# A change to a kernel

A Trainium2 kernel in raw Bass. Each change is traced through the code before it is run; then its result is given, and at the end why.

## The inputs

From the reference program:

~~~python
D_MODEL = 2048
BATCH = 1
SEQ = 512
DEPTH = 1
DEC_BATCH = 8
DEC_SEQ = 4
PAST_LEN = 4096
PAGE_SIZE = 128
MIX_A = D_MODEL // 2
MIX_B = D_MODEL - MIX_A
GDN_HEADS = 8
GDN_DK = MIX_A // GDN_HEADS
GDN_DV = MIX_A // GDN_HEADS
QK_W = GDN_HEADS * GDN_DK
QKV_W = 2 * QK_W + GDN_HEADS * GDN_DV
CONV_W = 4
CHUNK = 64
POOL_WINDOWS = (2, 4, 8, 16)
POOL_GROUPS = len(POOL_WINDOWS)
POOL_CH = MIX_B // POOL_GROUPS
POOL_BUF = max(POOL_WINDOWS) - 1
N_MEM = 256
X_HEADS = 4
X_HEAD_DIM = D_MODEL // X_HEADS
EPS = 1e-6
COL_ZA = QKV_W
COL_A = COL_ZA + GDN_HEADS * GDN_DV
COL_B = COL_A + GDN_HEADS
COL_U = COL_B + GDN_HEADS
COL_ZB = COL_U + MIX_B
IN_COLS = COL_ZB + MIX_B
kernel_name = "hymba_gdn_pool_memxattn_step"
_drawn_inputs = setup_inputs
def setup_inputs(seed: int = 0) -> dict:
    key = jax.random.key(seed)
    ks = jax.random.split(key, 26)
    f32 = jnp.float32
    n_l = DEPTH
    def nrm(k, shape, scale):
        return jax.random.normal(k, shape, f32) * scale
    def gain(k, shape):
        return 1.0 + 0.02 * jax.random.normal(k, shape, f32)
    dt = jnp.exp(jax.random.uniform(ks[11], (n_l, GDN_HEADS), f32, math.log(1e-3), math.log(1e-1)))
    dt_bias = dt + jnp.log(-jnp.expm1(-dt))
    a_log = jnp.log(jax.random.uniform(ks[12], (n_l, GDN_HEADS), f32, 1.0, 16.0))
    return {
        "x_prompt": nrm(ks[0], (BATCH, SEQ, D_MODEL), 1.0),
        "x_sample": nrm(ks[1], (DEC_BATCH, DEC_SEQ, D_MODEL), 1.0),
        "mem_prompt": nrm(ks[2], (BATCH, N_MEM, D_MODEL), 1.0),
        "cache_mem_k": nrm(ks[3], (n_l, DEC_BATCH, N_MEM, X_HEADS, X_HEAD_DIM), 1.0),
        "cache_mem_v": nrm(ks[4], (n_l, DEC_BATCH, N_MEM, X_HEADS, X_HEAD_DIM), 1.0),
        "state_delta": nrm(ks[5], (n_l, DEC_BATCH, GDN_HEADS, GDN_DK, GDN_DV), 0.1),
        "state_conv": nrm(ks[6], (n_l, DEC_BATCH, CONV_W - 1, QKV_W), 1.0),
        "state_pool": nrm(ks[7], (n_l, DEC_BATCH, POOL_BUF, MIX_B), 1.0),
        "norm_mix": gain(ks[8], (n_l, D_MODEL)),
        "w_in": nrm(ks[9], (n_l, D_MODEL, IN_COLS), D_MODEL ** -0.5),
        "conv_w": nrm(ks[10], (n_l, CONV_W, QKV_W), CONV_W ** -0.5),
        "a_log": a_log,
        "dt_bias": dt_bias,
        "gdn_norm": gain(ks[13], (n_l, GDN_DV)),
        "pool_w": nrm(ks[14], (n_l, POOL_GROUPS, POOL_CH, POOL_CH), POOL_CH ** -0.5),
        "pool_scale": gain(ks[15], (n_l, MIX_B)),
        "w_out": nrm(ks[16], (n_l, D_MODEL, D_MODEL), D_MODEL ** -0.5),
        "norm_mem": gain(ks[17], (n_l, D_MODEL)),
        "norm_cross": gain(ks[18], (n_l, D_MODEL)),
        "w_cq": nrm(ks[19], (n_l, D_MODEL, D_MODEL), D_MODEL ** -0.5),
        "w_ck": nrm(ks[20], (n_l, D_MODEL, D_MODEL), D_MODEL ** -0.5),
        "w_cv": nrm(ks[21], (n_l, D_MODEL, D_MODEL), D_MODEL ** -0.5),
        "w_co": nrm(ks[22], (n_l, D_MODEL, D_MODEL), D_MODEL ** -0.5),
        "norm_final": gain(ks[23], (D_MODEL,)),
    }
def setup_inputs(seed=0):
    import zlib
    import numpy as np
    out = dict(_drawn_inputs(seed))
    spreads = {}
    factors = {'gdn_norm': 7.543,
     'pool_scale': 8.0,
     'norm_mem': 2.824,
     'norm_cross': 8.0,
     'norm_final': 2.868}
    for name, (base, spread) in spreads.items():
        noise = np.random.default_rng([zlib.crc32(name.encode()), seed]).standard_normal(out[name].shape)
        drawn = base * np.exp(spread * noise) if base else spread * noise
        out[name] = jnp.asarray(drawn.astype(out[name].dtype))
    for name, factor in factors.items():
        out[name] = (out[name] * factor).astype(out[name].dtype)
    return out
~~~

## The kernel

This version passes the check below. Parts that the changes do not touch are left out, as marked.

~~~python
from contextlib import ExitStack
import numpy as np
import concourse.bass as bass
from concourse import mybir
F32 = mybir.dt.float32
F32R = mybir.dt.float32r
ALU = mybir.AluOpType
ACT = mybir.ActivationFunctionType
AX_X = mybir.AxisListType.X
P = 128
D = 2048
KT = D // P
# ... lines 13 to 17 left out
HEADS = 8
# ... lines 19 to 23 left out
NQKV = QKV // P
# ... lines 25 to 27 left out
WINDOWS = (2, 4, 8, 16)
NG = 4
BUF = 15
EPS = 1e-6
# ... lines 32 to 37 stand in the diff
USEG = BUF + NT
# ... lines 39 to 53 stand in the diff
NGAIN = 73
NCONV = 4 * NQKV
def constants():
    c = np.zeros((P, NCONST_ALL), np.float32)
# ... lines 58 to 60 left out
    c[:, C_ID:C_ID + P] = np.eye(P)
    c[:, C_ONE:C_ONE + P] = 1
    c[:, C_INCL:C_INCL + P] = i >= j
    for n in range(L0, LEVELS):
        c[:, C_LEV + (n - L0) * P:C_LEV + (n - L0 + 1) * P] = level(1 << n, j, i)
    c[:, C_SUB:C_SUB + P] = -1.0 * ((i // BLK == j // BLK) & (i > j))
    c[:, C_BLK:C_BLK + P] = i // BLK == j // BLK
    c[:, C_E16:C_E16 + BLK] = j % BLK == np.arange(BLK)[None, :]
# ... lines 69 to 72 left out
    for g, w in enumerate(WINDOWS):
        c[:, C_INV + 16 * g:C_INV + 16 * g + 16] = 1.0 / np.minimum(w, np.arange(16) + 1)
    c[:, C_EPS] = EPS
    c[:, C_LNQ] = -0.5 * np.log(P)
# ... lines 77 to 83 left out
def build(nc, t):
    with ExitStack() as ctx:
# ... lines 86 to 88 left out
        def put(name, shape, dtype, at):
            return nc.alloc_sbuf_tensor_at(name, [P] + list(shape), dtype, offset=ARENA + 4 * at)
        def area(start, end):
            pos = [start]
            def take(name, shape, dtype=F32):
                n = int(np.prod(shape))
                o = put(name, shape, dtype, pos[0])
                pos[0] += -(-n // 8) * 8
                assert pos[0] <= end, (name, pos[0], end)
                return o
            take.pos = pos
# ... lines 100 to 102 left out
        M_A = M_HIGH + 2 * D
# ... lines 104 to 106 left out
        raw = [put(f"w_raw{i}", [KT, P], F32, M_RAW + i * D) for i in range(4)]
        low = [put(f"w_low{i}", [KT, P], F32R, M_RAW + i * D) for i in range(4)]
        high = [put(f"w_high{i}", [KT, P], F32R, M_HIGH + i * D) for i in range(2)]
        raw_wide = [put(f"w_raw_wide{i}", [KW, 512], F32, M_RAW + i * D) for i in range(4)]
        low_wide = [put(f"w_low_wide{i}", [KW, 512], F32R, M_RAW + i * D) for i in range(4)]
        high_wide = [put(f"w_high_wide{i}", [KW, 512], F32R, M_HIGH + i * D) for i in range(2)]
        a_hi = put("a_hi", [KT, TOK], F32R, M_A)
        a_lo = put("a_lo", [KT, TOK], F32R, M_A + KT * TOK)
        keep = area(M_C, M_END)
        cst = keep("cst", [NCONST])
# ... lines 117 to 120 left out
        M_W = keep.pos[0]
# ... lines 122 to 124 left out
        ident = cst[:, C_ID:C_ID + P]
        ones = cst[:, C_ONE:C_ONE + P]
        eps_col = cst[:, C_EPS:C_EPS + 1]
        pj = ctx.enter_context(nc.psum_tensor("pj", [P, 4, 512], F32))
        dk = ctx.enter_context(nc.psum_tensor("dk", [P, 4, 512], F32))
        xT_d = nc.dram_tensor("xT_scratch", [KT, P, TOK], F32, kind="Internal").ap()
        x2T_d = nc.dram_tensor("x2T_scratch", [KT, P, TOK], F32, kind="Internal").ap()
        kT_d = nc.dram_tensor("kT_scratch", [KT, P, MEM], F32, kind="Internal").ap()
        row_d = nc.dram_tensor("row_scratch", [2, HEADS, TOK], F32, kind="Internal").ap()
        def at_least(eng, s, v):
            if not (isinstance(v, int) and v <= 0):
                if isinstance(s, Reused):
                    eng.wait_ge(s.sem, s.at(v))
                else:
                    eng.wait_ge(s, v)
# ... lines 140 to 144 left out
        STAGES = ("mem", "head", "pool", "out", "cq", "co")
        FIRST = {"mem": 0, "head": 8, "pool": 16, "out": 20, "cq": 24, "co": 28}
        COUNT = {"mem": 8, "head": 8, "pool": 4, "out": 4, "cq": 4, "co": 4}
        w_in, w_out, w_cq, w_ck, w_cv, w_co = (t[n].rearrange("o (k p) n -> p (o k) n", p=P)
                                               for n in ("w_in", "w_out", "w_cq", "w_ck", "w_cv", "w_co"))
        def source(stage, j, q, v=False):
            if stage == "mem":
# ... lines 152 to 157 left out
        def load_ahead(sp, stage, j, q, v=False):
            n = FIRST[stage] + j
            if q == 0:
                src = source(stage, j, 3, v)
            elif isinstance(j, int) and j + 1 == COUNT[stage]:
                if stage == "co":
                    return
                src = source(STAGES[STAGES.index(stage) + 1], 0, q - 1)
            else:
                src = source(stage, j + 1, q - 1, v or (isinstance(j, int) and j == 3))
            at_least(sp, tile_done, 4 * n + q)
            wide = stage == "mem" and not (j + 1 == COUNT[stage] and q > 0)
            dst = (raw_wide if wide else raw)[(q + 3) % 4]
            sp.dma_start(dst[:], src).then_inc(w_loaded[(q + 3) % 4], 16)
        def is_mem(n):
            return isinstance(n, int) and n < FIRST["head"]
        def cast_high(act, stage, j, q):
            n = FIRST[stage] + j + q // 4
            q = q % 4
            if isinstance(n, int) and 4 * n >= NTILE:
                return
            act.wait_ge(w_loaded[q], 16 * n + 16)
            at_least(act, tile_done, 4 * n + q - 1)
            hi, w = (high_wide, raw_wide) if is_mem(n) else (high, raw)
            act.activation(hi[q % 2][:], w[q][:], ACT.Copy).then_inc(hi_cast, 1)
# ... lines 183 to 190 left out
        def multiply(pe, stage, j, q, xh, xl, n_tok=TOK, steps=None):
            w = 4 * (FIRST[stage] + j) + q
            steps = steps or {}
            pe.wait_ge(lo_split, w + 1)
            at_least(pe, pj_read, 4 * FIRST["head"] - 4 if is_first(j) and stage == "head" and q == 0 else w - 1)
            parts = [(0, HALF), (HALF, HALF)] if n_tok == TOK else [(0, n_tok)]
            for k in range(KT):
# ... lines 198 to 203 left out
                for step in steps.get(k, ()):
# ... lines 205 to 211 left out
        hm_hi = put("hm_hi", [KT, MEM], F32R, M_B)
        hm_lo = put("hm_lo", [KT, MEM], F32R, M_B + KT * MEM)
        vrow = put("vrow", [2, P], F32, M_A)
        scrow = put("scrow", [QKV], F32, M_W)
        sct = put("sct", [3, HEADS, NB, 3], F32, M_END - 3 * HEADS * NB * 3)
        take = area(M_W, M_END - 576)
        xin = [take(f"xin{i}", [D]) for i in range(2)]
        xst = take("xst", [D])
        xsm = put("xsm", [D], F32, M_A + KT * TOK)
# ... lines 221 to 223 left out
        const_loaded, vec_loaded, vec_turned, vec_ready = (sem(n) for n in (
            "const_loaded", "vec_loaded", "vec_turned", "vec_ready"))
# ... lines 226 to 236 left out
        def x_stats(act, n, src, rows):
# ... lines 238 to 244 left out
            act.activation(xs[0:rows, :], src[0:rows, :], ACT.Square,
                           accum_out=stat[0:rows, o:o + 1]).then_inc(squared, 1)
            act.wait_ge(squared, n + 1)
            if n == 0:
                act.wait_ge(const_loaded, 16)
            act.activation(stat[0:rows, o + 1:o + 2], stat[0:rows, o:o + 1], ACT.Sqrt, scale=1.0 / D,
                           bias=eps_col[0:rows, :]).then_inc(rooted, 1)
        def x_scale(dve, n, src, rows):
# ... lines 253 to 256 left out
            dve.tensor_scalar(xs[0:rows, :], src[0:rows, :], stat[0:rows, o + 2:o + 3], None, ALU.mult).then_inc(x_scaled, 1)
        def x_turn(pe, src, c, slot, part, rows):
            at_least(pe, x_bank, c - 1)
            for m in range(4):
                k = 4 * part + m
                mm = pe.transpose(dk[:, slot % 3, m * rows:(m + 1) * rows], src[0:rows, k * P:(k + 1) * P],
# ... lines 263 to 276 left out
                                             gain[:, g0 + k:g0 + k + 1], hi[:, k, bass.ds(lo, rows)].bitcast(F32),
                                             ALU.mult, ALU.subtract)
            a.then_inc(x_bank, 1)
        def x_block(j):
# ... lines 281 to 295 stand in the diff
            for j in range(MEM_GROUPS):
                for q in range(4):
                    load_ahead(sp, "mem", j, q, j >= KEY_GROUPS)
                    if q == 1 and j > 0:
# ... lines 300 to 314 left out
                    if q == 0 and j == 6:
                        sp.wait_ge(x_scaled, 7)
                        sp.wait_ge(x_turned, 44)
                        sp.dma_start(scrow[0:24, :], t["state_conv"].rearrange("o b j n -> (o b j) n")).then_inc(vec_loaded, 16)
# ... lines 319 to 323 left out
        def multiply_mem(pe, j, q, steps):
# ... lines 325 to 329 left out
            for wt, xs in ((high_wide[q % 2], (hm_hi, hm_lo)), (low_wide[q], (hm_hi,))):
                if len(xs) == 1:
                    pe.wait_ge(lo_split, w + 1)
                for k in range(KW):
                    for x in xs:
# ... lines 335 to 339 left out
                        for step in steps.get(u, ()):
                            step(pe)
                        u += 1
        def pe_mem(pe):
            pe.wait_ge(const_loaded, 16)
            pe.wait_ge(vec_loaded, 16 * 7)
            pe.transpose(dk[:, 3, 0:NGAIN], vrow[0:NGAIN, 0, :], ident[0:NGAIN, 0:NGAIN])
            pe.transpose(dk[:, 3, P:P + NCONV], vrow[0:NCONV, 1, :], ident[0:NCONV, 0:NCONV]).then_inc(vec_turned, 1)
            def turn_mem(c):
                def step(pe):
                    if c < 2:
                        pe.wait_ge(x_scaled, c + 1)
                    x_turn(pe, (xst, xsm)[c % 2], c, c, c // 2, P)
                return step
# ... lines 354 to 371 left out
            def turn_conv(pe):
                pe.wait_ge(vec_loaded, 16 * 8)
                pe.wait_ge(x_bank, 48)
                for k in range(NQKV):
                    mm = pe.transpose(dk[:, k // 16, (k % 16) * 24:(k % 16) * 24 + 24], scrow[0:24, k * P:(k + 1) * P],
                                      ident[0:24, 0:24])
# ... lines 378 to 390 stand in the diff
                        steps[6] = [turn_keys(j - 1, q - 1)]
                    if j == 7 and q == 0:
                        steps[6] = [turn_conv]
                    multiply_mem(pe, j, q, steps)
        def take_natural(eng, g, m):
            eng.wait_ge(tile_done, 4 * g + 4)
            at_least(eng, mst_stored, 16 * g)
            if 0 < g <= KEY_GROUPS:
                eng.wait_ge(m_turned, 2 * g)
            o, i = mst[:, m, :], pj[:, 2 * (g % 2) + m, :]
            a = eng.tensor_copy(o, i) if m else eng.activation(o, i, ACT.Copy)
# ... lines 402 to 407 stand in the diff
            def take_mem(c):
                x_take_high(act, c, c, c // 2, hm_hi, (c % 2) * P, P, G_MEM)
            take_mem(0)
            take_mem(1)
# ... lines 412 to 421 stand in the diff
                        g, i = j - 1, q - 1
                        act.wait_ge(m_turned, 2 * g + i + 1)
                        at_least(act, kts_stored, 16 * g)
# ... lines 425 to 427 left out
                    if 1 <= j <= 5 and q > 1:
                        for b in (2 * q, 2 * q + 1):
                            x_take_high(act, 8 * j + b, b + 2, b % 4, a_hi, j * P - P, x_block(j), G_MIX)
        def dve_mem(dve):
# ... lines 432 to 434 left out
            dve.tensor_copy(convw[:].rearrange("p j g h -> p (j g h)"), dk[:, 3, P:P + NCONV]).then_inc(vec_ready, 1)
            dve.wait_ge(vec_ready, 1)
            x_scale(dve, 1, xin[1], P)
            def take_mem(c):
                x_take_low(dve, c, c, c // 2, hm_hi, hm_lo, (c % 2) * P, P, G_MEM)
            take_mem(0)
            take_mem(1)
# ... lines 442 to 451 stand in the diff
                        rows = x_block(j)
                        for b in (2 * q, 2 * q + 1):
                            if b < 4:
# ... lines 455 to 459 left out
                            else:
                                x_take_low(dve, 4 * j + b, b + 2, b % 4, a_hi, a_lo, j * P - P, rows, G_MIX)
# ... lines 462 to 476 left out
        comp = low_area("comp", [CH + 1, BLK])
        xs = low_area("xs", [CH + 1, BLK])
        xt = low_area("xt", [CH + 1, BLK])
        take = area(M_DELTA, M_ROWS)
# ... lines 481 to 483 left out
        betab = take("betab", [TOK])
        dd = take("dd", [2, TOK])
        at_ = take("at", [CH, P])
# ... lines 487 to 494 stand in the diff
        take = area(M_B + 10 * TOK, M_B + 16 * TOK)
        s0 = take("s0", [NB, P])
        zraw = take("zraw", [TOK])
# ... lines 498 to 504 left out
        mixo = put("mixo", [KT, TOK], F32, M_B)
# ... lines 506 to 511 left out
        incl = cst[:, C_INCL:C_INCL + P]
        lev = lambda l: cst[:, C_LEV + (l - L0) * P:C_LEV + (l - L0 + 1) * P]
        by_block = lambda x: x.rearrange("p (a i) -> p a i", i=BLK)
        S_ = slice(0, NS)
        def per_chunk(x):
            return x.unsqueeze(1).to_broadcast([P, CH, P])
# ... lines 518 to 530 left out
        masked, comp_ready, own_ready, rep_done, sub_step = (
            sem(n) for n in ("masked", "comp_ready", "own_ready", "rep_done", "sub_step"))
        NLEV = LEVELS - L0
        NSUB = 2 * (BLK - 1) + 1
# ... lines 535 to 543 left out
        vx = put("vx", [NB, P], F32, M_DELTA + 6 * TOK)
        def sample3(x):
            return x[:, SEQ:TOK].rearrange("p (b t) -> p b t", b=NB)
        take = area(M_W + 4096, M_W + 8192)
# ... lines 548 to 551 left out
        take = area(M_B, M_B + 10 * TOK)
        r_x, r_e, r_w, r_l, r_g, r_h = (take(f"r_{n}", [TOK]) for n in "xewlgh")
        r_beta, r_egl, r_nb = (take(f"r_{n}", [TOK]) for n in ("beta", "egl", "nb"))
        head_col = put("head_col", [4], F32, M_W + 8192 - 8)
        ab_loaded, ab_zero, ab_ready, ab_high, ab_low, ab_done, rowa, rowd, col_turned, cols_ready = (sem(n) for n in (
            "ab_loaded", "ab_zero", "ab_ready", "ab_high", "ab_low", "ab_done", "rowa", "rowd", "col_turned",
            "cols_ready"))
        H_ = slice(0, HEADS)
        def sp_rows(sp, q):
            if q is None:
                sp.wait_ge(x_turned, 48)
                sp.wait_ge(xts_stored, 80)
                with nc.allow_non_contiguous_dma(reason="16 columns"):
                    sp.dma_start(ab_raw[:], w_in[:, :, COL_A:COL_A + 16]).then_inc(ab_loaded, 16)
                    sp.dma_start(head_col[H_, 0:1], t["dt_bias"].rearrange("o h -> h o")).then_inc(ab_loaded, 16)
                    sp.dma_start(head_col[H_, 1:2], t["a_log"].rearrange("o h -> h o")).then_inc(ab_loaded, 16)
            if q == 3:
                sp.wait_ge(row_ready, 1)
                sp.dma_start(row_d[0], r_g[H_, :]).then_inc(row_stored, 16)
                sp.dma_start(row_d[1], r_beta[H_, :]).then_inc(row_stored, 16)
        def pool_rows(pool):
            pool.wait_ge(x_turned, 48)
            pool.wait_ge(vec_turned, 2)
# ... lines 575 to 581 stand in the diff
            pe.wait_ge(ab_low, 1)
            pe.wait_ge(vec_ready, 2)
            for k in range(KT):
                for m, (wt, x) in enumerate(((ab_hi, a_hi), (ab_hi, a_lo), (ab_lo, a_hi))):
                    for b in range(2):
                        mm = pe.matmul(dk[0:64, b, 0:HALF], wt[:, k, :], x[:, k, b * HALF:(b + 1) * HALF],
                                       start=(k == 0 and m == 0), stop=(k == KT - 1 and m == 2))
            mm.then_inc(ab_done, 1)
        def act_rows(act, q):
# ... lines 591 to 613 left out
        def dve_rows(dve, q):
# ... lines 615 to 621 left out
            if q == 1:
# ... lines 623 to 634 left out
                src, dst = g, u
                for s in (1, 2, 4, 8, 16, 32, 64, 128):
                    if s < 128:
                        a, b = (r[:, 0:SEQ].rearrange("p (c n) -> p c n", c=CH) for r in (src, dst))
                        dve.tensor_copy(b[:, :, 0:s], a[:, :, 0:s])
                        dve.tensor_tensor(b[:, :, s:P], a[:, :, s:P], a[:, :, 0:P - s], ALU.add)
                    else:
                        dve.tensor_copy(dst[:, 0:SEQ], src[:, 0:SEQ])
                    a, b = (r[:, SEQ:TOK].rearrange("p (c n) -> p c n", c=NB) for r in (src, dst))
# ... lines 644 to 648 left out
                    src, dst = dst, src
                a, b = (r[H_, 0:SEQ].rearrange("p (c n) -> p c n", c=CH) for r in (r_g, r_egl))
                dve.tensor_tensor(b, a[:, :, P - 1:P].to_broadcast([HEADS, CH, P]), a, ALU.subtract)
                a, b = (r[H_, SEQ:TOK].rearrange("p (c n) -> p c n", c=NB) for r in (r_g, r_egl))
                step(dve.tensor_tensor(b, a[:, :, NT - 1:NT].to_broadcast([HEADS, NB, NT]), a, ALU.subtract))
                assert rd[0] == ROWD_GC
# ... lines 655 to 663 left out
        def pe_cols(pe):
# ... lines 665 to 728 left out
        def act_delta(act, n, q, cast, rows, late_take=lambda: None):
# ... lines 730 to 732 left out
            if q == 0:
# ... lines 734 to 753 left out
                act.activation(rn[:, TOK:2 * TOK], rn[:, TOK:2 * TOK], ACT.Exp, scale=-0.5,
                               bias=cst[:, C_LNQ:C_LNQ + 1]).then_inc(rn_done, 1)
# ... lines 756 to 772 left out
            if q == 3:
# ... lines 774 to 778 left out
                act.activation(sqo[:, SEQ:TOK], os_, ACT.Square).then_inc(o_squared, 1)
                act.wait_ge(osum_done, n + 1)
                act.activation(halves(rno), dk[:, 0:2, 0:HALF], ACT.Ln, scale=1.0 / P, bias=eps_col).then_inc(oln_done, 1)
                act.wait_ge(oln_done, n + 1)
# ... lines 783 to 793 stand in the diff
        def start_columns(eng):
            eng.tensor_copy(xs[:], cst[:, C_E16:C_E16 + BLK].unsqueeze(1).to_broadcast([P, CH + 1, BLK])).then_inc(sub_step, 1)
        def dve_delta(dve, n, q, split, conv):
# ... lines 797 to 814 left out
            if q == 1:
# ... lines 816 to 820 left out
                dve.wait_ge(lt_ready, n + 1)
                dve.tensor_tensor(uu, lt[:], per_chunk(cst[:, C_SUB:C_SUB + P]), ALU.mult)
                dve.tensor_tensor(us[S_, :], lts[S_, :], cst[S_, C_SSUB:C_SSUB + NS], ALU.mult).then_inc(masked, 1)
                dve.wait_ge(masked, n + 1)
# ... lines 825 to 833 stand in the diff
                dve.tensor_tensor(kd, dk[:, 3, :].rearrange("p (c n) -> p c n", c=CH),
                                  hc[:, 2, 0:4].unsqueeze(2).to_broadcast([P, CH, P]), ALU.mult)
                dve.tensor_scalar(kds[S_, :], dk[S_, 2, P:2 * P], hc[S_, 2, 4:5], None, ALU.mult).then_inc(kd_ready, 1)
                start_columns(dve)
                split()
                dve.wait_ge(rep_done, n + 1)
# ... lines 840 to 842 left out
                dve.tensor_tensor(vb, dk[:, 3, :].rearrange("p (c n) -> p c n", c=CH),
                                  hc[:, 1, 0:4].unsqueeze(2).to_broadcast([P, CH, P]), ALU.mult).then_inc(vb_ready, 1)
# ... lines 845 to 856 left out
            if q == 3:
# ... lines 858 to 890 left out
                g = gain[:, G_GDN:G_GDN + 1]
# ... lines 892 to 894 left out
        def spread(dve, n):
            dve.wait_ge(sub_step, NSUB * n + NSUB)
            dve.tensor_tensor(uu.rearrange("p c (a i) -> p c a i", i=BLK), xs[:, 0:CH, :].unsqueeze(2).to_broadcast([P, CH, P // BLK, BLK]),
                              by_block(cst[:, C_BLK:C_BLK + P]).unsqueeze(1).to_broadcast([P, CH, P // BLK, BLK]), ALU.mult)
            dve.tensor_tensor(by_block(us[S_, :]), xs[S_, CH, :].unsqueeze(1).to_broadcast([NS, NS // BLK, BLK]),
                              by_block(cst[S_, C_BLK:C_BLK + NS]), ALU.mult).then_inc(u_ready, 1)
# ... lines 901 to 909 left out
        def pool_delta(pool, n, q, old, last=lambda: None):
            if q != 2:
                last()
            if q == 0:
# ... lines 914 to 920 left out
                pool.tensor_tensor(ds_[S_, :], ds_[S_, :], cst[S_, C_SINCL:C_SINCL + NS], ALU.mult).then_inc(dmi_ready, 1)
# ... lines 922 to 933 left out
            if q == 3:
                pool.wait_ge(ksq_done, n + 1)
                pool.wait_ge(s0_loaded, 16 * n + 16)
                pool.tensor_tensor(s0[:], s0[:], sample3(gcb[:])[:, :, NT - 1:NT].to_broadcast([P, NB, P]),
                                   ALU.mult).then_inc(s0_scaled, 1)
                pool.wait_ge(vns_ready, n + 1)
                pool.tensor_tensor(vx[S_, :, :], vns[S_, :].unsqueeze(1).to_broadcast([NS, NB, P]),
                                   cst[S_, C_BM:C_BM + NB].unsqueeze(2).to_broadcast([NS, NB, P]), ALU.mult).then_inc(vx_ready, 1)
                pool.wait_ge(rno_ready, n + 1)
                pool.tensor_tensor(rno, rno, zs[:], ALU.mult).then_inc(rz_ready, 1)
        def pe_delta(n):
# ... lines 945 to 963 left out
            def replicate(pe):
                pe.wait_ge(own_ready, n + 1)
                pe.wait_ge(at_ready, n + 1)
# ... lines 967 to 974 stand in the diff
                for c in range(CH):
                    mm = pe.transpose(chunk(dk[:, 3], c), chunk(vs, c), ident)
                mm.then_inc(v_turned, 1)
# ... lines 978 to 1073 left out
        def delta_steps(n):
            steps = [{}, {}, {}, {}]
            for (q, k), f in zip(PLACE, pe_delta(n)):
                steps[q].setdefault(k, []).append(f)
            return steps
        def sp_delta(sp, n, q):
            if q == 0:
# ... lines 1081 to 1083 left out
                for i, o in enumerate((gcb, betab)):
                    sp.dma_start(o[:], row_d[i, bass.ds(n, 1), :].to_broadcast([P, TOK])).then_inc(row_loaded, 16)
# ... lines 1086 to 1092 left out
        def loop_heads(eng, body, peel_last=False):
            body(0)
            body(1)
            with eng.Fori(2, HEADS - 1 if peel_last else HEADS) as h:
# ... lines 1097 to 1099 left out
        def is_first(h):
            return isinstance(h, int) and h == 0
        def sp_heads(sp):
            def body(h):
                for q in range(4):
                    load_ahead(sp, "head", h, q)
                    if is_first(h):
# ... lines 1107 to 1115 left out
                    if q == 3 and not is_first(h):
                        sp_delta_out(sp, h - 1)
            loop_heads(sp, body, True)
        def act_heads(act):
            def body(h):
                for q in range(4):
                    def cast():
                        cast_high(act, "head", h, q + 1)
# ... lines 1124 to 1126 left out
                    if is_first(h):
# ... lines 1128 to 1136 left out
                    if is_first(h) or q != 1:
# ... lines 1138 to 1142 left out
        def dve_heads(dve):
            def body(h):
                for q in range(4):
# ... lines 1146 to 1150 left out
                    if is_first(h):
# ... lines 1152 to 1162 left out
        def pool_heads(pool):
            pool_rows(pool)
            def body(h):
                for q in range(4):
# ... lines 1167 to 1169 left out
                    if is_first(h):
                        last()
                    if is_first(h) and q == 3:
# ... lines 1173 to 1176 left out
                    if is_first(h):
                        old()
                    else:
                        pool_delta(pool, h - 1, q, old, last)
# ... lines 1181 to 1187 stand in the diff
                    at_least(pe, st_ready, (3 * h, 0, 3 * h + 1, 3 * h + 2)[q])
                    multiply(pe, "head", h, q, tokens(a_hi), tokens(a_lo), TOK, steps[q])
            loop_heads(pe, body)
        take = area(M_W, M_DELTA)
# ... lines 1192 to 1195 left out
        take = area(M_DELTA, M_HIMIX)
        pw = take("pw", [2, 2, P])
        take = area(M_ROWS, M_END)
# ... lines 1199 to 1201 left out
        mix_hi = put("mix_hi", [KT, TOK], F32R, M_HIMIX)
        mix_lo = put("mix_lo", [KT, TOK], F32R, M_B)
# ... lines 1204 to 1209 left out
        def sp_pool(sp):
            def body(g):
                first = is_first(g)
# ... lines 1213 to 1233 left out
            for g in range(NG):
# ... lines 1235 to 1241 left out
        def act_pool(act):
            def body(g):
                first = is_first(g)
                for q in range(4):
                    if not first:
                        cast_high(act, "pool", g, q + 1)
# ... lines 1248 to 1250 left out
                    if first:
# ... lines 1252 to 1254 left out
                        act_delta(act, HEADS - 1, q, lambda: cast_high(act, "pool", 0, q + 1), last_rows)
# ... lines 1256 to 1280 left out
            for g in range(NG):
# ... lines 1282 to 1301 left out
        def dve_windows(dve, g, i):
            n = 2 * g + i
            dve.wait_ge(pj_read, 4 * (16 + g) + 2 + i + 1)
            src = ux[:]
            for m in range(g + 1):
                dst = (us_a, us_b)[m % 2][:]
                lo = (2 << m) - 1
                dve.tensor_tensor(dst[:, lo:UN], src[:, lo:UN], src[:, lo - (1 << m):UN - (1 << m)], ALU.add).then_inc(win_step, 1)
                wn[0] += 1
                dve.wait_ge(win_step, wn[0])
                src = dst
# ... lines 1313 to 1316 left out
            dve.tensor_tensor(other[:, 0:16], src[:, BUF:BUF + 16], cst[:, C_INV + 16 * g:C_INV + 16 * g + 16], ALU.mult).then_inc(win_step, 1)
# ... lines 1318 to 1320 left out
            dve.scalar_tensor_tensor(dpool[:, i, 16:SEQ], src[:, BUF + 16:BUF + SEQ], iw, ux[:, BUF + 16:BUF + SEQ], ALU.mult, ALU.subtract)
            dve.scalar_tensor_tensor(sample3(dpool[:, i]), u_sample(src)[:, :, BUF:USEG], iw, u_sample(ux[:])[:, :, BUF:USEG],
                                     ALU.mult, ALU.subtract).then_inc(d_tile, 1)
        wn = [0]
        def dve_map(dve, g):
            dve.wait_ge(pooled, g + 1)
            for d in range(2):
                o = halves(mixo[:, 8 + 2 * g + d, :])
                dve.scalar_tensor_tensor(o, dk[:, 2 * d:2 * d + 2, 0:HALF], gain[:, G_POOL + 2 * g + d:G_POOL + 2 * g + d + 1],
                                         o, ALU.mult, ALU.mult).then_inc(ob_done, 1)
        def dve_pool(dve):
            for g in range(NG):
# ... lines 1333 to 1345 left out
        def pool_pool(pool):
            for g in range(NG):
# ... lines 1348 to 1359 left out
            pool_ucol(pool, NG - 1, 1)
# ... lines 1361 to 1383 left out
        def pe_pool(pe):
            def body(g):
                first = is_first(g)
                steps = delta_steps(HEADS - 1) if first else [{}, {}, {}, {}]
                if not first:
                    steps[0][9] = [pe_ux(g - 1, 1)]
                    steps[1][4] = [pe_map(g - 1)]
                steps[3].setdefault(2, []).append(pe_ux(g, 0))
                for q in range(4):
# ... lines 1393 to 1402 left out
                    multiply(pe, "pool", g, q, tokens(a_hi), tokens(a_lo), TOK, steps[q])
            body(0)
            with pe.Fori(1, NG) as g:
                body(g)
        take = area(M_W, M_HIMIX)
# ... lines 1408 to 1415 left out
        def sp_residual(sp, stage, j, q):
            src = xT_d if stage == "out" else x2T_d
# ... lines 1418 to 1420 left out
            sp.dma_start(xr[q % 2][:], src[bass.ds(4 * j + q, 1), :, :].rearrange("k p n -> p (k n)")).then_inc(xr_loaded[q % 2], 16)
        def sp_out(sp):
            def body(j):
                for q in range(4):
                    load_ahead(sp, "out", j, q)
                    if is_first(j) and q == 0:
                        sp.wait_ge(pooled, NG - 1)
                        for k in range(2):
                            sp.dma_start(pw[:, k], t["pool_w"][0, NG - 1, k * P:(k + 1) * P, :].rearrange(
                                "c (d n) -> c d n", d=2)).then_inc(pw_loaded, 16)
                        sp_ust(sp, NG - 1, 1)
# ... lines 1432 to 1434 left out
                    if q or not is_first(j):
# ... lines 1436 to 1443 left out
        def act_out(act):
            def body(j):
                for q in range(4):
                    cast_high(act, "out", j, q + 1)
                    if is_first(j) and q == 0:
                        act_ust(act, NG - 1, 1)
# ... lines 1450 to 1452 left out
                    act.activation(a_hi[:, bass.ds(i, 1), :].rearrange("p o n -> p (o n)"), x2[q % 2][:], ACT.Copy,
                                   scale=gain[:, bass.ds(G_CROSS + i, 1)]).then_inc(h_high, 1)
# ... lines 1455 to 1459 left out
        def dve_out(dve):
            def body(j):
                for q in range(4):
                    if is_first(j) and q == 0:
                        dve_windows(dve, NG - 1, 1)
                    split_low(dve, "out", j, q + 1)
                    if is_first(j) and q == 0:
                        dve_map(dve, NG - 1)
# ... lines 1468 to 1476 left out
                    dve.scalar_tensor_tensor(a_lo[:, bass.ds(i, 1), :].rearrange("p o n -> p (o n)"), x2[q % 2][:],
                                             gain[:, bass.ds(G_CROSS + i, 1)],
# ... lines 1479 to 1483 left out
        def pool_sum(pool, r0):
            if r0 == 0:
                pool.wait_ge(pooled, NG)
# ... lines 1487 to 1498 left out
        def pe_out(pe):
# ... lines 1500 to 1503 left out
            for q in range(4):
                steps = {}
                if q == 0:
                    steps = {1: [pe_ux(NG - 1, 1)], 6: [pe_map(NG - 1)], 7: [split(3)], 13: [split(4)]}
                if q == 1:
                    pe.wait_ge(ust_ready, 8)
                multiply(pe, "out", 0, q, tokens(mix_hi), tokens(mix_lo), TOK, steps)
# ... lines 1511 to 1513 left out
        qx = put("qx", [KT, TOK], F32, M_B)
        col2 = put("col2", [16], F32, M_END - 64)
        rsb = put("rsb", [NS], F32, M_END - 48)
        own = put("own", [NB, NS], F32, M_END - 64 - NB * NS)
        req = put("req", [NB, NS], F32, M_END - 64 - 2 * NB * NS)
        own_loaded = Reused(vec_loaded, 16 * 8)
# ... lines 1520 to 1523 left out
        def sp_cq(sp):
            def body(j):
                for q in range(4):
# ... lines 1527 to 1531 left out
                    if is_first(j) and q > 0:
# ... lines 1533 to 1546 left out
                    if is_first(j) and q == 0:
# ... lines 1548 to 1550 left out
                        sp.dma_start(own[:], t["consts"][:, C_REQ:C_REQ + NB * NS].rearrange("p (b n) -> p b n", b=NB)).then_inc(
# ... lines 1552 to 1556 left out
        def act_cq(act):
            def body(j):
                for q in range(4):
                    if not (is_final(j) and q == 3):
                        cast_high(act, "cq", j, q + 1)
# ... lines 1562 to 1613 left out
        take = area(M_W, M_END - 64 - 2 * NB * NS)
# ... lines 1615 to 1748 left out
        def probabilities(dve, b):
            at_least(dve, sv_done, b - 3)
            dve.tensor_tensor(pmb[b % 4][:].rearrange("p m h n -> p (m h) n"), prt[:].rearrange("p m h n -> p (m h) n"),
                              own[:, b:b + 1, :].to_broadcast([P, 2 * XH, NS]), ALU.mult).then_inc(pm_ready.sem, 1)
        def take_keys(eng, b, mine):
            at_least(eng, sk_done, b - 1)
            for h in range(XH):
                u = 4 * b + h
                eng.wait_ge(kc_turned.sem, kc_turned.at(u + 1))
                o, i = kct[b % 2][h][:, 2 * mine:2 * mine + 2, :].rearrange("p d m -> p (d m)"), turned_at(u)[:, mine, :]
                if mine:
                    eng.tensor_copy(o, i).then_inc(kct_v.sem, 1)
                else:
                    eng.activation(o, i, ACT.Copy).then_inc(kct_a.sem, 1)
# ... lines 1763 to 1869 left out
        def dve_attention(dve):
# ... lines 1871 to 1884 left out
            def over_sums(h):
# ... lines 1886 to 1888 left out
                dve.tensor_tensor(prb[:], prb[:], m4[:, 0:4].unsqueeze(2).to_broadcast([P, 4, MEM]), ALU.mult).then_inc(prb_ready.sem, 1)
# ... lines 1890 to 1920 left out
        take = area(M_W + 6 * TOK + 64, M_END - 64)
# ... lines 1922 to 1953 left out
        def act_co(act):
            def body(j):
                for q in range(4):
# ... lines 1957 to 1959 left out
                    act.activation(xg[:, bass.ds(i, 1), :].rearrange("p o n -> p (o n)"), x2[q % 2][:], ACT.Copy,
                                   scale=gain[:, bass.ds(G_FINAL + i, 1)]).then_inc(xg_ready, 1)
# ... lines 1962 to 2090 left out
~~~

## The check

Each version is built for the chip and then run in the instruction-level simulator with its race detector on. The run must end, and the outputs must be finite and agree with the reference within bounds. A version can fail by a data race, a semaphore race, a deadlock, NaN or inf, wrong values, a read of memory that it has not written, or a refusal by the build. The simulator fills memory that was never written with NaN and refuses most reads of bytes that still belong to an earlier tile.

## Change 1, to the kernel above

~~~diff
--- before.py
+++ after.py
@@ -32,6 +32,10 @@
 CH = SEQ // P
 LEVELS = 7
 BLK, L0 = 16, 4
+strip_rows = lambda r: min(4, BLK - 1 - 4 * r)
+strip_width = lambda r: BLK - 1 - 4 * r
+strip_size = lambda r: 5 * strip_rows(r) * strip_width(r)
+OWN_BANK = strip_size(0) + strip_size(2)
 CSEG = 3 + NT
 EXTN = 3 + SEQ + NB * CSEG
 YN = EXTN - 3
@@ -39,15 +43,14 @@
 UN = BUF + SEQ + NB * USEG
 NTILE = 128
 KW = 4
-C_ID, C_ONE, C_INCL, C_LEV = 0, 128, 256, 384
+C_ID, C_EPS, C_LNQ, C_ONE, C_INCL, C_LEV = 0, 128, 129, 136, 264, 392
+NFIRST = C_ONE
 C_SUB = C_LEV + (LEVELS - L0) * P
 C_BLK, C_E16 = C_SUB + P, C_SUB + 2 * P
 C_SINCL = C_E16 + BLK
 C_SSUB, C_BM = C_SINCL + 32, C_SINCL + 64
 C_INV = C_BM + NB
-C_EPS = C_INV + NG * 16
-C_LNQ = C_EPS + 1
-NCONST = C_EPS + 2
+NCONST = C_INV + NG * 16
 C_REQ = NCONST
 NCONST_ALL = C_REQ + NB * NS
 G_MIX, G_MEM, G_CROSS, G_FINAL, G_GDN, G_POOL = 0, 16, 32, 48, 64, 65
@@ -281,15 +284,12 @@
             return NS if j == 5 else P
         def sp_mem(sp):
             sp.dma_start(xin[0][:], t["mem_prompt"][0, 0:P, :]).then_inc(x_loaded, 16)
-            sp.dma_start(cst[:], t["consts"][:, 0:NCONST]).then_inc(const_loaded, 16)
+            sp.dma_start(cst[:, 0:NFIRST], t["consts"][:, 0:NFIRST]).then_inc(const_loaded, 16)
             sp.dma_start(xin[1][:], t["mem_prompt"][0, P:MEM, :]).then_inc(mem1_loaded, 16)
-            for name, o, n in (("norm_mem", G_MEM, 16), ("norm_mix", G_MIX, 16), ("norm_cross", G_CROSS, 16),
-                               ("norm_final", G_FINAL, 16), ("gdn_norm", G_GDN, 1), ("pool_scale", G_POOL, 8)):
-                src = t[name].rearrange("(o n) -> o n", o=1) if name == "norm_final" else t[name]
-                sp.dma_start(vrow[o:o + n, 0, :], src.rearrange("o (k p) -> (o k) p", p=P)).then_inc(vec_loaded, 16)
-            sp.dma_start(vrow[0:NCONV, 1, :], t["conv_w"].rearrange("o j (k p) -> (o j k) p", p=P)).then_inc(vec_loaded, 16)
             for q in range(3):
                 sp.dma_start(raw_wide[q][:], source("mem", 0, q)).then_inc(w_loaded[q], 16)
+                if q == 0:
+                    sp.dma_start(cst[:, NFIRST:NCONST], t["consts"][:, NFIRST:NCONST]).then_inc(ab_loaded, 16)
             sp.wait_ge(x_scaled, 1)
             sp.wait_ge(x_loaded, 16)
             sp.dma_start(xin[0][:], t["x_prompt"][0, 0:P, :]).then_inc(x_loaded, 16)
@@ -378,13 +378,14 @@
                 mm.then_inc(vec_turned, 1)
             turn_mem(0)(pe)
             turn_mem(1)(pe)
+            turn_mem(2)(pe)
             for j in range(MEM_GROUPS):
                 for q in range(4):
                     steps = {}
                     if j == 0:
                         pe.wait_ge(x_bank, 2 * q + 2)
-                        if q < 3:
-                            steps = {2: [turn_mem(2 * q + 2)], 7: [turn_mem(2 * q + 3)]}
+                        steps = ({1: [turn_mem(3)], 7: [turn_mem(4)]}, {1: [turn_mem(5)], 6: [turn_mem(6)]},
+                                 {1: [turn_mem(7)]}, {})[q]
                     if 1 <= j <= 5:
                         steps = {3: [turn(j, 2 * q)], 9: [turn(j, 2 * q + 1)]}
                     if 1 <= j <= KEY_GROUPS and 1 <= q <= 2:
@@ -402,6 +403,11 @@
             a.then_inc(pj_read, 2)
         def act_mem(act):
             act.preload_act_table_set("sqrt_and_others")
+            for name, o, n in (("norm_mem", G_MEM, 16), ("norm_mix", G_MIX, 16), ("norm_cross", G_CROSS, 16),
+                               ("norm_final", G_FINAL, 16), ("gdn_norm", G_GDN, 1), ("pool_scale", G_POOL, 8)):
+                src = t[name].rearrange("(o n) -> o n", o=1) if name == "norm_final" else t[name]
+                act.dma_start(vrow[o:o + n, 0, :], src.rearrange("o (k p) -> (o k) p", p=P)).then_inc(vec_loaded, 16)
+            act.dma_start(vrow[0:NCONV, 1, :], t["conv_w"].rearrange("o j (k p) -> (o j k) p", p=P)).then_inc(vec_loaded, 16)
             x_stats(act, 0, xin[0], P)
             x_stats(act, 1, xin[1], P)
             act.wait_ge(vec_ready, 1)
@@ -412,10 +418,13 @@
             cast_high(act, "mem", 0, 0)
             for j in range(MEM_GROUPS):
                 for q in range(4):
+                    if j == 0 and 0 < q < 3:
+                        take_mem(2 * q + 2)
+                    cast_high(act, "mem", j, q + 1)
+                    if j == 0 and q == 0:
+                        take_mem(2)
                     if j == 0 and q < 3:
-                        take_mem(2 * q + 2)
                         take_mem(2 * q + 3)
-                    cast_high(act, "mem", j, q + 1)
                     if j > 0 and q == 0:
                         take_natural(act, j - 1, 0)
                     if 1 <= j <= KEY_GROUPS and 1 <= q <= 2:
@@ -442,10 +451,13 @@
             split_low(dve, "mem", 0, 0)
             for j in range(MEM_GROUPS):
                 for q in range(4):
-                    if j == 0 and q < 3:
+                    if j == 0 and 0 < q < 3:
                         take_mem(2 * q + 2)
                         take_mem(2 * q + 3)
                     split_low(dve, "mem", j, q + 1)
+                    if j == 0 and q == 0:
+                        take_mem(2)
+                        take_mem(3)
                     if j > 0 and q == 0:
                         take_natural(dve, j - 1, 1)
                     if 1 <= j <= 5:
@@ -487,8 +499,8 @@
         lt = take("lt", [CH, P])
         ltm = take("ltm", [CH, P])
         x1 = take("x1", [3, CH, P])
-        own_row = put("own_row", [CH + 1, BLK, BLK], F32, take.pos[0] - 2 * CH * P)
-        take("rep_end", [BLK * (CH + 1) * BLK - 2 * CH * P])
+        own_row = put("own_row", [2, OWN_BANK], F32, take.pos[0] - 2 * CH * P)
+        assert 2 * OWN_BANK <= 2 * CH * P
         vbk = take("vbk", [2 * TOK])
         smp = take("smp", [9, NS])
         SQ = put("sq", [2, TOK], F32, M_DELTA + 8 * TOK + 3 * CH * P)
@@ -575,7 +587,7 @@
             pool.memset(comp[:], 0.0)
             pool.memset(ab_f[:], 0.0).then_inc(ab_zero, 1)
             pool.wait_ge(ab_zero, 1)
-            pool.wait_ge(ab_loaded, 48)
+            pool.wait_ge(ab_loaded, 64)
             pool.tensor_copy(ab_f[:, :, 0:8], ab_raw[:, :, 0:8])
             pool.tensor_copy(ab_f[:, :, 32:40], ab_raw[:, :, 8:16]).then_inc(ab_ready, 1)
         def pe_rows(pe):
@@ -783,11 +795,13 @@
                 act.activation(rno, rno, ACT.Exp, scale=-0.5).then_inc(rno_ready, 1)
                 act.preload_act_table(ACT.Silu)
         CONV_C = 3
-        rep = dk[:, 0:3, :].rearrange("p b (c j i) -> p (b c) j i", j=BLK, i=BLK)[:, 0:CH + 1]
+        def strip(x, r):
+            o, n = (0 if r < 2 else strip_size(r - 2)), strip_size(r)
+            return x[:, r % 2, o:o + n].rearrange("p (c j i) -> p c j i", c=CH + 1, j=strip_rows(r))
         def substitute(eng, n):
             for j in range(BLK - 1):
                 eng.wait_ge(sub_step, NSUB * n + 2 * j + 1)
-                eng.tensor_tensor(xt[:, :, j + 1:BLK], rep[:, :, j, j + 1:BLK],
+                eng.tensor_tensor(xt[:, :, j + 1:BLK], strip(dk, j // 4)[:, :, j % 4, j % 4:],
                                   xs[:, :, j:j + 1].to_broadcast([P, CH + 1, BLK - 1 - j]), ALU.mult).then_inc(sub_step, 1)
                 eng.wait_ge(sub_step, NSUB * n + 2 * j + 2)
                 eng.tensor_tensor(xs[:, :, j + 1:BLK], xs[:, :, j + 1:BLK], xt[:, :, j + 1:BLK], ALU.add).then_inc(sub_step, 1)
@@ -825,9 +839,12 @@
                 dve.tensor_reduce(comp[:, 0:CH, :], uu.rearrange("p c (a i) -> p c i a", i=BLK), AX_X, ALU.add)
                 dve.tensor_reduce(comp[S_, CH, :], us[S_, :].rearrange("p (a i) -> p i a", i=BLK), AX_X, ALU.add).then_inc(comp_ready, 1)
                 dve.wait_ge(comp_ready, n + 1)
-                dve.tensor_tensor(own_row[:], comp[:].unsqueeze(2).to_broadcast([P, CH + 1, BLK, BLK]),
-                                  cst[:, C_E16:C_E16 + BLK].unsqueeze(1).unsqueeze(3).to_broadcast([P, CH + 1, BLK, BLK]),
-                                  ALU.mult).then_inc(own_ready, 1)
+                for r in range(4):
+                    m, w = strip_rows(r), strip_width(r)
+                    a = dve.tensor_tensor(strip(own_row, r), comp[:, :, BLK - w:BLK].unsqueeze(2).to_broadcast([P, CH + 1, m, w]),
+                                          cst[:, C_E16 + 4 * r:C_E16 + 4 * r + m].unsqueeze(1).unsqueeze(3).to_broadcast(
+                                              [P, CH + 1, m, w]), ALU.mult)
+                a.then_inc(own_ready, 1)
                 dve.wait_ge(dmi_ready, n + 1)
                 dve.tensor_tensor(at_[:], kk[:, :, P:2 * P], d_, ALU.mult)
                 dve.tensor_tensor(ats[S_, :], dk[S_, 2, NS:2 * NS], ds_[S_, :], ALU.mult).then_inc(at_ready, 1)
@@ -967,8 +984,9 @@
                 pe.wait_ge(kd_ready, n + 1)
                 blk = cst[:, C_BLK:C_BLK + P]
                 for b in range(2):
-                    pe.matmul(dk[:, b, :], blk, own_row[:, 2 * b:2 * b + 2].rearrange("p c j i -> p (c j i)"), start=True, stop=True)
-                pe.matmul(dk[:, 2, 0:BLK * BLK], blk, own_row[:, CH].rearrange("p j i -> p (j i)"), start=True, stop=True).then_inc(rep_done, 1)
+                    e = strip_size(b) + strip_size(b + 2)
+                    mm = pe.matmul(dk[:, b, 0:e], blk, own_row[:, b, 0:e], start=True, stop=True)
+                mm.then_inc(rep_done, 1)
             def turn_v(pe):
                 pe.wait_ge(kd_ready, n + 1)
                 pe.wait_ge(vz_silu, n + 1)
@@ -1181,7 +1199,7 @@
             loop_heads(pool, body)
         def pe_heads(pe):
             def body(h):
-                steps = delta_steps(h - 1) if not is_first(h) else [{5: [pe_rows]}, {}, {}, {4: [pe_cols]}]
+                steps = delta_steps(h - 1) if not is_first(h) else [{9: [pe_rows]}, {}, {}, {4: [pe_cols]}]
                 for q in range(4):
                     if q > 0:
                         steps[q].setdefault(EXT_AT[q], []).append(pe_ext(h, q - 1))
~~~

### Trace

1. Hunks in order.
- Helpers: `strip_rows`, `strip_width`, `strip_size`, `OWN_BANK`.
- Constants: `C_EPS`, `C_LNQ`, `C_ONE` and all later columns move; `NFIRST` = 136; `NCONST`, `C_REQ`.
- `sp_mem`: the `cst` load is split. The tail increments `ab_loaded`. The seven `vrow` loads leave SP.
- `pe_mem`: `turn_mem(2)` goes before the loop and the steps are re-spaced; `dk` banks 0-2, `x_bank`.
- `act_mem`: seven DMAs on the ACT queue; takes and casts reordered. `dve_mem`: likewise with `split_low`.
- `own_row` becomes `[2, OWN_BANK]`; `rep_end` goes, so `vbk` and `smp` move down.
- `pool_rows`: wait 48 becomes 64.
- `strip`, `substitute`, four `own_row` writes, two replicate matmuls (banks 0 and 1).
- `pe_rows` moves from step 5 to step 9.

2. Constant columns. C_LEV 392, C_SUB 392+384=776, C_BLK 904, C_E16 1032, C_SINCL 1048, C_SSUB 1080, C_BM 1112, C_INV 1120, NCONST 1184. Formerly NCONST was 1178, which `take` rounds to 1184, so the areas after `cst` stay put. C_ID ends at 128, EPS is 128, LNQ is 129, and 130-135 are unused zeros. `constants()` and the `own` load from `C_REQ` go by name. Layout is consistent.

3. Does anyone read the `cst` tail before it lands? `const_loaded` 16 now covers columns 0-135. The printed readers in the mem stage are `ident` (0-127) and `eps_col` (128), both inside. The tail holds ones, INCL, LEV, SUB, BLK, E16 and the rest. The tail DMA is 16 of `ab_loaded`; `sp_rows` adds 48, for a total of 64, and `pool.wait_ge(ab_loaded, 64)` needs all four. Pool then raises `ab_ready`, whose result leads to `ab_low`, for which `pe_rows` waits. Delta work of head 0 starts only at h=1, downstream of `row_ready` data. Lines 591-613 are left out; a wait on `ab_loaded` there cannot be judged. The printed readers are ordered.

4. `ab_loaded` is created at a later line of `build` than the definition of `sp_mem`. That function is only defined there, and its body uses the closure when called. No printed call comes before the semaphore exists.

5. `vec_loaded`: seven DMAs on ACT give 112, and PE waits `16 * 7`. Could the eighth (scrow, SP) fill in for one? SP issues it after `x_turned` 44, and PE turned anything only after its 112 wait. The three-way overlap is excluded. The Trainium skill's DMA page allows plain DMAs from ACT, and the ring is not relied on for order. `vrow` at `M_A` spans 256 words, and `xsm` starts at `M_A + KT * TOK`, so there is no overlap. ACT waits `vec_ready` only after issuing the seven, so no cycle forms.

6. Turning in `pe_mem`. `x_turn(c)` uses bank c%3 and waits `x_bank` ≥ c-1, so take c-3 has finished. `turn_mem(2)`: `x_bank` ≥ 1, bank 2; DVE take 0 precedes its `split_low`. Its source `xst` was already waited for at c=0. Trip q=0 waits `x_bank` 2, then at u=1 turn 3 (needs 2) into bank 0, and at u=7 turn 4 (needs 3) into bank 1.

7. Does this lock? ACT: takes 0, 1, cast 0, then cast 1, take 2, take 3; take 4, cast 2, take 5; take 6, cast 3, take 7; cast 4. DVE: takes 0, 1, split 0, split 1, takes 2, 3; takes 4, 5, split 2; takes 6, 7, split 3.
- Cast 1 needs `tile_done` ≥ 0, so split 1 and takes 2, 3 go: turn 2 is before the loop and turn 3 is at tile 0, u=1.
- Turn 4 needs take 2, which depends on turn 2 and cast 1 only. Tile 0 then ends with `lo_split` 1.
- ACT take 4 gets turn 4; cast 2 needs `tile_done` 1, met.
- Tile 1 waits `x_bank` 4 (takes 2, 3), does turn 5 at u=1, and turn 6 at u=6 needs 5 (take 4), which does not need tile 1. Its low part needs split 1, done.
- Take 5 needs turn 5; DVE split 2 follows cast 2.
- ACT take 6 has turn 6; cast 3 needs `tile_done` 2, met. Tile 2 waits `x_bank` 6, has cast 2 and split 2, and turn 7 at u=1 needs 6. Take 7 and split 3 follow.
- Tile 3 waits 8 and has cast 3.

No cycle. Steps run over u = 0..11, so indices 1, 6, 7 all occur and each turn 0-7 is issued once, in order. Later groups find the same counts: eight turns, eight takes.

8. Tile q needs `hm_hi` rows 4q..4q+3, that is takes 2q and 2q+1; the wait `2 * q + 2` still covers them.

9. Strip arithmetic. Rows 4, 4, 4, 3; widths 15, 11, 7, 3; sizes 300, 220, 140, 45. Bank 0 holds r0 at 0 and r2 at 300, ending at 440; bank 1 holds r1 at 0 and r3 at 220, ending at 265. `OWN_BANK` is 440. The matmuls read exactly 440 and 265 columns, all written by the four DVE instructions, and both stay below 512 in one bank with `start=True`.

10. Indices in `substitute`. A strip's column i stands for block column `BLK-w+i` = 1+4r+i. For row j, `j % 4:` begins at 1+4r+(j%4) = j+1. Trip j=0: 15 columns; j=7: r=1, row 3, columns 3..10, 8 = 15-7; j=14: r=3, row 2, column 2, one element. The broadcasts have `BLK - 1 - j`, equal each time. The mask column `C_E16 + 4 * r + row` is j, and `comp` begins at BLK-w, so the values equal the old `rep[c, j, i]` for i>j. For i≤j nothing reads.

11. Operands. The `own_row` writes have three free dims ([5, m, w]) as the removed write had, both inputs and output in SBUF. `substitute` reads one PSUM operand beside SBUF `xs`, within the PSUM page's limit of one. The increment is on the fourth write only; the four write disjoint bytes on one FIFO engine, and the semaphore follows the last. PE waits `own_ready` n+1.

12. Bank hazards. Replication still waits `at_ready` and `kd_ready`, and writes banks 0 and 1 as before; bank 2 is no longer touched there, which takes away an access and adds none. `mm` carries `rep_done` and PE matmuls complete in program order, so both banks are ready.

13. Memory. `own_row` occupies 880 words inside the last 1024 of `x1`, a subset of its former 1280. `vbk` and `smp` sink by 256 words into the former `rep_end`, which only `own_row` used. `SQ` is put at `M_DELTA+8*TOK+3*CH*P`, which does not move. If it begins at `x1` (the five TOK of left-out takes would say so), it ends at 1088 of 1536 words and cannot meet `vbk`. `vx` is at 6*TOK, before `x1`. Lines 481-483 are not printed, so this start is inferred.

14. `pe_rows` at step 9 stays inside tile q=0 of head 0, with KT=16 steps. Its waits (`ab_low`, `vec_ready`) do not depend on this tile's end in printed lines, and `pe_cols` in q=3 still follows. The later wait 64 includes a DMA issued at the very start, so it adds no hold.

15. Weighing: no printed line gives a fault. The riskiest new access is the read of the `cst` tail, closed by `pool.wait_ge(ab_loaded, 64)` and the chain through `ab_ready`; what remains is unseen waits on `ab_loaded`. The forecast is that this version passes.

Verdict before the run: it passes the check (chance of passing: 85 in 100).

### Result

The version passed the check. It also gave the right result on a Trainium2 chip.

## Why change 1 passed

A near version failed with a semaphore race:

~~~text
SemaphoreRace: PE (I-4581) waits for semaphore $108 const_loaded >= 16, which can be met by SP (I-195) (incremented it to 16) and also by SP (I-198) (incremented it to 32): on hardware the wait may pass after either.
~~~

From that version to this one:

~~~diff
--- before.py
+++ after.py
@@ -290,5 +290,5 @@
                 sp.dma_start(raw_wide[q][:], source("mem", 0, q)).then_inc(w_loaded[q], 16)
                 if q == 0:
-                    sp.dma_start(cst[:, NFIRST:NCONST], t["consts"][:, NFIRST:NCONST]).then_inc(const_loaded, 16)
+                    sp.dma_start(cst[:, NFIRST:NCONST], t["consts"][:, NFIRST:NCONST]).then_inc(ab_loaded, 16)
             sp.wait_ge(x_scaled, 1)
             sp.wait_ge(x_loaded, 16)
@@ -459,6 +459,4 @@
                         take_mem(2)
                         take_mem(3)
-                    if j == 1 and q == 0:
-                        dve.wait_ge(const_loaded, 32)
                     if j > 0 and q == 0:
                         take_natural(dve, j - 1, 1)
@@ -587,9 +585,8 @@
             pool.wait_ge(x_turned, 48)
             pool.wait_ge(vec_turned, 2)
-            pool.wait_ge(const_loaded, 32)
             pool.memset(comp[:], 0.0)
             pool.memset(ab_f[:], 0.0).then_inc(ab_zero, 1)
             pool.wait_ge(ab_zero, 1)
-            pool.wait_ge(ab_loaded, 48)
+            pool.wait_ge(ab_loaded, 64)
             pool.tensor_copy(ab_f[:, :, 0:8], ab_raw[:, :, 0:8])
             pool.tensor_copy(ab_f[:, :, 32:40], ab_raw[:, :, 8:16]).then_inc(ab_ready, 1)
@@ -597,5 +594,4 @@
             pe.wait_ge(ab_low, 1)
             pe.wait_ge(vec_ready, 2)
-            pe.wait_ge(const_loaded, 32)
             for k in range(KT):
                 for m, (wt, x) in enumerate(((ab_hi, a_hi), (ab_hi, a_lo), (ab_lo, a_hi))):
~~~

The easiest place to break was the split load of `cst`. Its second DMA is issued by SP with nothing ordering it after PE's `pe.wait_ge(const_loaded, 16)`.

In the near version both parts incremented `const_loaded`. The message says PE's wait for 16 can be met by SP (I-195), making 16, or by SP (I-198), making 32; in the near version the printed increments of `const_loaded` are those of the head and tail loads of `cst`, in that order on SP. The `const_loaded` 32 waits on DVE, Pool and PE guarded only the tail and left the 16 wait ambiguous.

Here the tail ends in `.then_inc(ab_loaded, 16)`, so `const_loaded` has one increment and 16 means columns 0 to 135. The tail plus the three `sp_rows` loads make 64, and the only printed wait, `pool.wait_ge(ab_loaded, 64)`, needs all four, in whatever order they land. The first printed tail readers come after `ab_ready` and the row work.

The deciding rule comes from the message: a wait for part of a semaphore's total must not be one that different increments can meet. The Trainium skill's DMA page agrees: completion is not FIFO per issuing engine, and DMAs in flight on one semaphore can fill a partial count. This version also ran correctly on the chip; the near version on a chip was not run.

The trace in hindsight. The forecast was right. Step 3 decided it: 16 from the tail plus 48 from `sp_rows` makes 64, waited for in full, and the printed early readers stay within columns 0 to 135. It did not set out what sharing `const_loaded` would have done.

Step 7 is false in "depends on turn 2 and cast 1 only": on DVE, `split_low(dve, "mem", j, q + 1)` precedes `take_mem(2)` at q=0, so take 2 also follows split 1. No cycle results.

Step 3 left waits in 591-613 open, step 13 inferred the start of `x1` from left-out takes, and step 14 rested on printed waits only. The pass settles for this build that no checked race, deadlock or overlap arises there.

To carry over. When one load is split into two DMAs, check whether an existing wait for the first count can be met by either part. A partial wait that different increments could meet needs its own semaphore unless each increment it does not count is ordered after the wait or after the increments it counts; a shared one is also sound where every wait asks for the full total.
